# A change to a kernel

A Trainium2 kernel in raw Bass. Each change is traced through the code before it is run; then its result is given, and at the end why.

## The inputs

From the reference program:

~~~python
D_MODEL = 2048
BATCH = 1
SEQ = 256
DEPTH = 1
EPS = 1e-6
BLOCK_Q = 128
CONV_WIDTH = D_MODEL // 2
CONV_GROUPS = 8
CONV_TAPS = 3
FOX_HEAD_DIM = 128
FOX_HEADS = (D_MODEL // 2) // FOX_HEAD_DIM
FOX_WIDTH = FOX_HEADS * FOX_HEAD_DIM
MEM_TOKENS = 256
MEM_HEADS = 4
MEM_HEAD_DIM = (D_MODEL // 2) // MEM_HEADS
MEM_WIDTH = MEM_HEADS * MEM_HEAD_DIM
N_BRANCHES = 3
D_FF = 4 * D_MODEL
IN_COLS = 3 * CONV_WIDTH + 3 * FOX_WIDTH + FOX_HEADS + MEM_WIDTH + N_BRANCHES * D_MODEL
kernel_name = "hybrid_gated_conv_fox_memxattn_block"
_drawn_inputs = setup_inputs
def setup_inputs(seed: int = 0) -> dict:
    key = jax.random.key(seed)
    ks = jax.random.split(key, 20)
    f32 = jnp.float32
    def nrm(k, shape, fan_in):
        return jax.random.normal(k, shape, f32) * (fan_in ** -0.5)
    def gain(k, n):
        return 1.0 + 0.02 * jax.random.normal(k, (n,), f32)
    return {
        "x": jax.random.normal(ks[0], (BATCH, SEQ, D_MODEL), f32),
        "mem": jax.random.normal(ks[1], (BATCH, MEM_TOKENS, D_MODEL), f32),
        "norm1_g": gain(ks[2], D_MODEL),
        "w_in": nrm(ks[3], (D_MODEL, IN_COLS), D_MODEL),
        "b_f": jax.random.uniform(ks[4], (FOX_HEADS,), f32, minval=1.0, maxval=4.0),
        "conv_w": nrm(ks[5], (CONV_TAPS, CONV_WIDTH), CONV_TAPS),
        "fox_q_g": gain(ks[6], FOX_HEAD_DIM),
        "fox_k_g": gain(ks[7], FOX_HEAD_DIM),
        "mem_norm_g": gain(ks[8], D_MODEL),
        "w_mem_kv": nrm(ks[9], (D_MODEL, 2 * MEM_WIDTH), D_MODEL),
        "mem_q_g": gain(ks[10], MEM_HEAD_DIM),
        "mem_k_g": gain(ks[11], MEM_HEAD_DIM),
        "w_conv_out": nrm(ks[12], (CONV_WIDTH, D_MODEL), CONV_WIDTH),
        "w_fox_out": nrm(ks[13], (FOX_WIDTH, D_MODEL), FOX_WIDTH),
        "w_mem_out": nrm(ks[14], (MEM_WIDTH, D_MODEL), MEM_WIDTH),
        "w_out": nrm(ks[15], (D_MODEL, D_MODEL), D_MODEL),
        "norm2_g": gain(ks[16], D_MODEL),
        "w_up": nrm(ks[17], (D_MODEL, D_FF), D_MODEL),
        "w_down": nrm(ks[18], (D_FF, D_MODEL), D_FF),
    }
def setup_inputs(seed=0):
    import zlib
    import numpy as np
    out = dict(_drawn_inputs(seed))
    spreads = {}
    factors = {'norm1_g': 2.925,
     'fox_q_g': 27.696,
     'fox_k_g': 32.698,
     'mem_norm_g': 8.0,
     'mem_q_g': 8.0,
     'mem_k_g': 8.0,
     'norm2_g': 13.016}
    for name, (base, spread) in spreads.items():
        noise = np.random.default_rng([zlib.crc32(name.encode()), seed]).standard_normal(out[name].shape)
        drawn = base * np.exp(spread * noise) if base else spread * noise
        out[name] = __import__('jax').numpy.asarray(drawn.astype(out[name].dtype))
    for name, factor in factors.items():
        out[name] = (out[name] * factor).astype(out[name].dtype)
    return out
~~~

## The kernel

This version passes the check below. Parts that the changes do not touch are left out, as marked.

~~~python
from contextlib import ExitStack
import concourse.bass as bass
from concourse import mybir
F32 = mybir.dt.float32
F32R = mybir.dt.float32r
BF16 = mybir.dt.bfloat16
ALU = mybir.AluOpType
ACT = mybir.ActivationFunctionType
AX_X = mybir.AxisListType.X
P = 128
D = 2048
TOK = 2
KT = D // P
CW = D // 2
EPS = 1e-6
NEG = -1e30
FH, MH = 8, 4
D_FF = 4 * D
COLS = 512
PK = 2
WARM = 32
PPB = KT // PK
HALF = PPB // 2
RING = 4
C_CONV_B, C_CONV_C, C_CONV_V = 0, CW, 2 * CW
C_FQ, C_FK, C_FV = 3 * CW, 4 * CW, 5 * CW
C_F = 6 * CW
C_MQ = C_F + FH
C_GATE = C_MQ + CW
NBC = CW // COLS
NBD = D // COLS
B_KV = 0
B_MQ = B_KV + NBD
B_FQ = B_MQ + NBC
B_FK = B_FQ + NBC
B_FV = B_FK + NBC
B_CC = B_FV + NBC
B_CV = B_CC + NBC
B_CB = B_CV + NBC
B_GATE = B_CB + NBC
B_PROJ = B_GATE + 3 * NBD
B_WO = B_PROJ + 3 * NBD
B_FF = B_WO + NBD
QUARTERS = D_FF // D
B_END = B_FF + 2 * NBD * QUARTERS
def first(b):
    if b <= B_PROJ:
        return PPB * b
    if b <= B_WO:
        return PPB * B_PROJ + HALF * (b - B_PROJ)
    return PPB * B_PROJ + HALF * (B_WO - B_PROJ) + PPB * (b - B_WO)
def end(b):
    return first(b + 1) - 1
def block_of(n):
    return max(b for b in range(B_END) if first(b) <= n)
def by_dve(b):
    if b < B_PROJ:
        return B_CV <= b < B_CB
    return b < B_FF or (b - B_FF) % (2 * NBD) >= NBD
def emptied(b):
    return sum(by_dve(c) == by_dve(b) for c in range(b + 1))
G_MK = 0
G_MQ = G_MK + MH
G_FQ = G_MQ + MH
G_FK = G_FQ + FH // 2
G_CONV = G_FK + FH // 2
G_MERGED = G_CONV + CW // P
G_X2 = G_MERGED + 2 * NBD
G_FF = G_X2 + 2 * NBD
def tr_bank(g):
    return 7 if g < G_CONV else 4 + g % 4
def mem_slot(h):
    return 64 + 8 * h
def fox_slot(h):
    return 96 + 6 * h
MK_SLOT, MQ_SLOT, FQ_SLOT, FK_SLOT = 28, 60, 76, 92
X_AT = 16
F_SLOT = first(B_MQ)
CONV_SLOT = first(B_GATE)
STRAIGHT = 4
def merged_end(j):
    return end(B_PROJ + 3 * j + 2)
def taken_at(b):
    return 17 if b == 0 else end(b) + 3
R_N1, R_NM, R_N2, R_CW = 0, KT, 2 * KT, 3 * KT
R_FQ = R_CW + 3 * (CW // P)
R_FK = R_FQ + 1
R_MQ = R_FK + 1
R_MK = R_MQ + 2
R_WF = R_MK + 2
WF_WIDE = 2 * FH
R_BF = R_WF + KT * FH
R_ALL = R_BF + FH
def head_slot(k):
    return mem_slot(k) if k < MH else fox_slot(k - MH)
def out_chunk(k):
    return FH + 2 * k if k < MH else k - MH
MEM_T_PARTS = (2, 2, 4, 4, 4)
MEM_SPANS = ((0, 256), (256, 512))
FOX_SPANS = ((0, P), (P, 3 * P))
def hi_groups(g):
    return max(0, g - G_MERGED)
class Steps:
    def __init__(self, dve, sem):
        self.dve, self.sem, self.n = dve, sem, 0
    def __call__(self, ins):
        self.n += 1
        ins.then_inc(self.sem, 1)
        self.dve.wait_ge(self.sem, self.n)
def build(nc, t, out):
    ctx = ExitStack()
    with ctx:
        def sb(name, shape, dt):
            return ctx.enter_context(nc.sbuf_tensor(name, shape, dt))
        def two_views(name_a, shape_a, dt_a, name_b, shape_b, dt_b):
            with ExitStack() as once:
                a = once.enter_context(nc.sbuf_tensor(name_a, shape_a, dt_a))
            return a, sb(name_b, shape_b, dt_b)
        def sem(name):
            return ctx.enter_context(nc.semaphore(name))
        raw = [sb(f"raw{i}", [P, PK, COLS], F32) for i in range(RING)]
        whi = [sb(f"whi{i}", [P, PK, COLS], F32R) for i in range(RING)]
        wlo = [sb(f"wlo{i}", [P, PK, COLS], F32R) for i in range(RING)]
        lhs_a = sb("lhs_a", [P, 2, KT, TOK * P], F32R)
        lhs_b = sb("lhs_b", [P, 2, KT, TOK * P], F32R)
        y_parts, conv = two_views("y_parts", [P, 2, CW // P, TOK * P], F32R,
                                  "conv", [P, 2, CW // P, TOK * P], F32)
        act_parts, pool_f = two_views("act_parts", [P, 2, KT, TOK * P], F32R,
                                      "wide", [P, 3 * D * TOK], F32)
        x_sb = sb("x_sb", [P, TOK, D], F32)
        wf_parts, stage = two_views("wf_parts", [P, WF_WIDE * KT + P], F32R,
                                    "stage", [P, TOK, COLS], F32)
        nlf_wide, junk = two_views("nlf_wide", [P, 2, TOK, 2, P], F32R,
                                   "junk", [P, TOK * COLS], F32)
        prob = sb("prob", [P, 520], F32)
        prob_t = sb("prob_t", [P, 512], F32)
        ident = sb("ident", [P, P], F32)
# ... lines 138 to 143 left out
        def small(n):
            at = [next(room) for _ in range(n)][0]
            return sm[:, at:at + n]
# ... lines 147 to 160 left out
        conv_u = conv[:, 0, :, :].rearrange("p c m -> p (c m)")
        conv_b = conv[:, 1, :, :].rearrange("p c m -> p (c m)")
        r_mem, r_x, r_2 = small(2), small(2), small(2)
# ... lines 164 to 172 left out
        bank = [ctx.enter_context(nc.psum_tensor(f"bank{i}", [P, 512], F32)) for i in range(8)]
        scores, p_bank, o_bank = bank[4], bank[5], bank[6]
        landed = [sem(f"landed{i}") for i in range(RING)]
        hi_ready, lo_ready = sem("hi_ready"), sem("lo_ready")
        piece_used = sem("piece_used")
        act_emptied, dve_emptied = sem("act_emptied"), sem("dve_emptied")
# ... lines 179 to 186 left out
        tr_made, tr_hi, tr_taken = sem("tr_made"), sem("tr_hi"), sem("tr_taken")
# ... lines 188 to 200 left out
        norm2_ready = sem("norm2_ready")
        relu_ready, sq_ready = sem("relu_ready"), sem("sq_ready")
        dve_step = sem("dve_step")
# ... lines 204 to 215 left out
        def projection_column(b):
            for at, start in ((B_GATE, C_GATE), (B_CB, C_CONV_B), (B_CV, C_CONV_V),
                              (B_CC, C_CONV_C), (B_FV, C_FV), (B_FK, C_FK), (B_FQ, C_FQ),
                              (B_MQ, C_MQ)):
                if b >= at:
                    return start + COLS * (b - at)
        def source(b):
            if b < B_MQ:
                return w_kv[:, :, COLS * b:COLS * (b + 1)]
            if b < B_PROJ:
                c = projection_column(b)
                return w_in[:, :, c:c + COLS]
            if b < B_WO:
                j, branch = divmod(b - B_PROJ, 3)
                return w_branch[branch][:, :, COLS * j:COLS * (j + 1)]
            j = b - B_WO
            return w_out[:, :, COLS * j:COLS * (j + 1)]
# ... lines 233 to 235 left out
            def load(n, src, base=None):
                if base is not None:
                    sp.wait_ge(lo_ready, base + (n - RING + 1))
                elif n >= RING:
                    sp.wait_ge(lo_ready, n - RING + 1)
                sp.dma_start(raw[n % RING][:], src).then_inc(landed[n % RING], 16)
            def load_block(b):
                for k in range(0, KT if not B_PROJ <= b < B_WO else CW // P, PK):
                    load(first(b) + k // PK, source(b)[:, k:k + PK, :])
# ... lines 245 to 299 left out
        def _(pool):
            pool.memset(ident[:], 0.0).then_inc(zeroed, 1)
            pool.memset(ident_h[:], 0.0).then_inc(zeroed, 1)
            pool.memset(upto_f, 1.0).then_inc(zeroed, 1)
            pool.memset(mask[:], 0.0).then_inc(zeroed, 1)
            pool.wait_ge(zeroed, 4)
            for m in (ident, ident_h):
                pool.affine_select(out=m[:], in_=m[:], compare_op=ALU.not_equal, fill=1.0, base=0,
                                   pattern=[[-1, P]], channel_multiplier=1).then_inc(consts, 1)
            pool.affine_select(out=upto_f[:, 0:P], in_=upto_f[:, 0:P], compare_op=ALU.is_ge, fill=0.0,
                               base=0, pattern=[[1, P]], channel_multiplier=-1).then_inc(consts, 1)
            pool.affine_select(out=mask[:], in_=mask[:], compare_op=ALU.is_ge, fill=NEG, base=0,
                               pattern=[[-1, P]], channel_multiplier=1).then_inc(consts, 1)
            pool.wait_ge(nlf_ready, 1)
            pool.wait_ge(normed, 4)
            for h in range(FH):
                if h >= 2:
                    pool.wait_ge(scores_made, MH + h - 1)
                for tok in range(TOK):
                    wide = nlf[:, FH * tok + h:FH * tok + h + 1].to_broadcast([P, P])
                    hi, lo = nlf_wide[:, h % 2, tok, 0, :], nlf_wide[:, h % 2, tok, 1, :]
                    pool.tensor_copy(hi, wide).then_inc(nlf_upper, 1)
                    pool.wait_ge(nlf_upper, TOK * h + tok + 1)
                    last = pool.tensor_tensor(lo, wide, hi.bitcast(F32), ALU.subtract)
                last.then_inc(nlf_spread, 1)
        @block.scalar
        def _(act):
            def split(n, base=0, base16=0):
                act.wait_ge(landed[n % RING], base16 + 16 * (n // RING + 1))
                if n >= RING:
                    act.wait_ge(piece_used, base + (n - RING + 1))
                act.activation(whi[n % RING][:], raw[n % RING][:], ACT.Copy).then_inc(hi_ready, 1)
            def empty(b, outs, scale, func=ACT.Copy, base=0):
                act.wait_ge(piece_used, base + (end(b) + 1))
                for tok in range(TOK):
                    src = bank[2 * (b % 2) + tok][:]
                    if len(outs[tok].shape) == 3:
                        src = src.rearrange("p (c n) -> p c n", n=P)
                    last = act.activation(outs[tok], src, func, scale=scale[:, tok:tok + 1])
                last.then_inc(act_emptied, 1)
            def by_head(region, c):
                v = region.rearrange("p (c t n) -> p c t n", t=TOK, n=P)
                return [v[:, 4 * c:4 * c + 4, tok, :] for tok in range(TOK)]
            def by_token(region, c):
                return [region[:, tok, COLS * c:COLS * (c + 1)] for tok in range(TOK)]
            def operand_hi(g, dst, k, gain):
                act.wait_ge(tr_made, g + 1)
                for j in range(PK):
                    last = act.activation(dst[:, 0, k + j, :],
                                          bank[tr_bank(g)][:, 256 * j:256 * (j + 1)], ACT.Copy,
                                          scale=col[:, gain + k + j:gain + k + j + 1])
                last.then_inc(tr_hi, 1)
            def square_root(i, n):
                act.wait_ge(var_ready, i + 1)
                act.activation(root[:, 0:n], var[:, 0:n], ACT.Sqrt).then_inc(root_ready, 1)
            def exponentials(k, spans):
                act.wait_ge(max_ready, k + 1)
                if k:
                    act.wait_ge(pt_made, k)
                for i, (a, b) in enumerate(spans):
                    act.activation(prob[:, a:b], scores[:, a:b], ACT.Exp, bias=neg_max[:, i:i + 1],
                                   accum_out=p_sum[:, i:i + 1]).then_inc(exp_done, 1)
            def attention_out_hi(k, chunk, n):
                act.wait_ge(pv_made, k + 1)
                act.activation(lhs_b[:, 0, chunk:chunk + n, :],
                               o_bank[:, 0:256 * n].rearrange("p (c n) -> p c n", c=n),
                               ACT.Copy).then_inc(o_hi, 1)
# ... lines 367 to 369 left out
            def operand_hi_raw(i, dst, k, gain):
                for j in range(PK):
                    last = act.activation(dst[:, 0, k + j, :], raw_t[:, k + j, :], ACT.Copy,
                                          scale=col[:, gain + k + j:gain + k + j + 1])
                last.then_inc(op_hi, 1)
            for n in range(first(B_GATE + STRAIGHT)):
# ... lines 376 to 443 left out
                for c in range(CW // P):
# ... lines 445 to 451 left out
                    if n == s + 4:
                        act.wait_ge(tr_taken, G_CONV + c + 1)
                        act.activation(y_parts[:, 0, c, :], y_sb, ACT.Copy).then_inc(y_hi, 1)
            with act.Fori(0, (B_PROJ - B_GATE - STRAIGHT) // 2) as i:
                n0, b0 = first(B_GATE + STRAIGHT), B_GATE + STRAIGHT
# ... lines 457 to 463 left out
            def plain_hi(g, k, dst, base=0):
                act.wait_ge(tr_made, base + (g + 1))
                act.activation(dst[:, 0, k:k + PK, :],
                               bank[tr_bank(g)][:].rearrange("p (c n) -> p c n", c=PK),
                               ACT.Copy).then_inc(tr_hi, 1)
            def relu(b, q0, k, base=0, baseq=0):
                act.wait_ge(piece_used, base + (end(b) + 1))
                if q0 or k:
                    act.wait_ge(tr_made, baseq + (G_FF + 2 * NBD * q0 + 2 * k))
                for tok in range(TOK):
                    last = act.activation(stage[:, tok, :], bank[2 * (b % 2) + tok][:], ACT.Relu,
                                          scale=r_2[:, tok:tok + 1])
                last.then_inc(act_emptied, 1)
            for n in range(first(B_PROJ), first(B_FF + 2 * NBD)):
# ... lines 478 to 480 left out
                for j in range(NBD):
# ... lines 482 to 485 left out
                    if n == e + 4:
                        act.wait_ge(dve_emptied, emptied(B_WO + j))
                        for tok in range(TOK):
                            if j or tok:
# ... lines 490 to 496 left out
                    e = end(B_FF + j)
                    if n == e + 3:
                        if j == 0:
                            act.wait_ge(norm2_ready, 1)
                        relu(B_FF + j, 0, j)
                    for a in range(2):
                        if n == e + 6 + a:
                            plain_hi(G_FF + 2 * j + a, 4 * j + 2 * a, act_parts)
                if n == end(B_WO + NBD - 1) + 5:
                    square_root(6, 2)
            with act.Fori(0, QUARTERS - 1) as i:
                n0, b0 = first(B_FF + 2 * NBD), B_FF + 2 * NBD
                by_n, by_g = i * (2 * NBD * PPB), i * (2 * NBD)
                for m in range(2 * NBD * PPB):
                    split(n0 + m, base=by_n, base16=i * (8 * NBD * PPB))
                    for k in range(NBD):
                        if m == PPB * k + 10:
                            relu(b0 + k, 1, k, base=by_n, baseq=by_g)
                        for a in range(2):
                            if m == PPB * k + 13 + a:
                                plain_hi(G_FF + 2 * NBD + 2 * k + a, 4 * k + 2 * a, act_parts,
                                          base=by_g)
        @block.vector
        def _(dve):
            step = Steps(dve, dve_step)
            def split(n, base=0):
                dve.wait_ge(hi_ready, base + (n + 1))
                dve.tensor_tensor(wlo[n % RING][:], raw[n % RING][:], whi[n % RING][:].bitcast(F32),
                                  ALU.subtract).then_inc(lo_ready, 1)
            def operand_lo(g, dst, k, gain):
                dve.wait_ge(tr_hi, hi_groups(g) + 1)
                for j in range(PK):
                    last = dve.scalar_tensor_tensor(
                        dst[:, 1, k + j, :], bank[tr_bank(g)][:, 256 * j:256 * (j + 1)],
                        col[:, gain + k + j:gain + k + j + 1],
                        dst[:, 0, k + j, :].bitcast(F32), ALU.mult, ALU.subtract)
                last.then_inc(tr_taken, 1)
            def operand_lo_raw(i, dst, k, gain):
                dve.wait_ge(op_hi, i + 1)
                for j in range(PK):
                    last = dve.scalar_tensor_tensor(dst[:, 1, k + j, :], raw_t[:, k + j, :],
                                                    col[:, gain + k + j:gain + k + j + 1],
                                                    dst[:, 0, k + j, :].bitcast(F32),
                                                    ALU.mult, ALU.subtract)
                last.then_inc(op_ready, 1)
            def plain_lo(g, k, dst, base=0):
                dve.wait_ge(tr_hi, base + (hi_groups(g) + 1))
                dve.tensor_tensor(dst[:, 1, k:k + PK, :],
                                  bank[tr_bank(g)][:].rearrange("p (c n) -> p c n", c=PK),
                                  dst[:, 0, k:k + PK, :].bitcast(F32),
                                  ALU.subtract).then_inc(tr_taken, 1)
            def variance(ss, n, width):
                step(dve.tensor_scalar(var[:, 0:n], ss, 1.0 / width, EPS, ALU.mult, ALU.add))
                dve.sem_inc(var_ready, 1)
            def inverse_root(i, n, dst, done=None):
                dve.wait_ge(root_ready, i + 1)
                a, y, u = var[:, 0:n], inv[:, 0:n], t_1[:, 0:n]
                step(dve.reciprocal(y, root[:, 0:n]))
                step(dve.tensor_tensor(u, y, y, ALU.mult))
                step(dve.tensor_tensor(u, u, a, ALU.mult))
                step(dve.tensor_scalar(u, u, -0.5, 1.5, ALU.mult, ALU.add))
                last = dve.tensor_tensor(dst, y, u, ALU.mult)
                if done is None:
                    step(last)
                else:
                    last.then_inc(done, 1)
                    dve.wait_ge(done, 1)
            def head_squares(b, region, c, dst):
                dve.wait_ge(act_emptied, emptied(b))
                part = region[:, 1024 * c:1024 * (c + 1)]
                step(dve.tensor_tensor(junk[:], part, part, ALU.mult))
                step(dve.tensor_reduce(dst, junk[:].rearrange("p (c n) -> p c n", n=P), AX_X, ALU.add))
            def scale_heads(region, r, halves):
                v = region.rearrange("p (h a t n) -> p a t h n", a=halves, t=TOK, n=P)
                r = r.rearrange("p (h t) -> p t h", t=TOK)
                for a in range(halves):
                    for tok in range(TOK):
                        w = v[:, a, tok]
                        last = dve.tensor_tensor(w, w, r[:, tok].unsqueeze(2).to_broadcast(w.shape),
                                                 ALU.mult)
                last.then_inc(normed, 1)
            def head_taken(g, region, at, gains):
                dve.wait_ge(tr_made, g + 1)
                w = 512 // len(gains)
                for j, gain in enumerate(gains):
                    last = dve.tensor_scalar(region[:, 512 * at + w * j:512 * at + w * (j + 1)],
                                             bank[tr_bank(g)][:, w * j:w * (j + 1)], gain, None,
                                             ALU.mult)
                last.then_inc(tr_taken, 1)
            for n in range(first(B_GATE + STRAIGHT)):
# ... lines 587 to 676 left out
                if n == F_SLOT + 8:
                    dve.wait_ge(exp_ready, 1)
                    dve.tensor_scalar(z_exp, z_exp, 1.0, None, ALU.add).then_inc(one_more, 1)
                if n == F_SLOT + 9:
                    dve.wait_ge(log_ready, 1)
                    dve.scalar_tensor_tensor(nlf, z_neg, 0.0, z_abs, ALU.max,
                                             ALU.add).then_inc(nlf_ready, 1)
                for b in (B_CV, B_CV + 1):
                    if n == taken_at(b):
                        dve.wait_ge(piece_used, end(b) + 1)
                        dve.wait_ge(act_emptied, emptied(B_CV - 1))
                        v = conv_u.rearrange("p (c t n) -> p c t n", t=TOK, n=P)
                        for tok in range(TOK):
                            u = v[:, 4 * (b - B_CV):4 * (b - B_CV) + 4, tok, :]
                            last = dve.scalar_tensor_tensor(
                                u, bank[2 * (b % 2) + tok][:].rearrange("p (c n) -> p c n", n=P),
                                r_x[:, tok:tok + 1], u, ALU.mult, ALU.mult)
                        last.then_inc(dve_emptied, 1)
                for k in range(MH + FH):
                    s = head_slot(k)
# ... lines 697 to 723 left out
                for c in range(CW // P):
# ... lines 725 to 736 left out
                    if n == s + 4:
                        dve.wait_ge(y_hi, c + 1)
                        dve.tensor_tensor(y_parts[:, 1, c, :], y_sb, y_parts[:, 0, c, :].bitcast(F32),
                                          ALU.subtract).then_inc(y_lo, 1)
                        dve.wait_ge(y_lo, c + 1)
            with dve.Fori(0, (B_PROJ - B_GATE - STRAIGHT) // 2) as i:
                for j in range(2 * PPB):
                    split(first(B_GATE + STRAIGHT) + j, base=i * (2 * PPB))
            def add_to_x(b, j, base=0, basee=0):
                dve.wait_ge(piece_used, base + (end(b) + 1))
                dve.wait_ge(dve_emptied, basee + (emptied(b) - 1))
                for tok in range(TOK):
                    v = x_sb[:, tok, COLS * j:COLS * (j + 1)]
                    last = dve.tensor_tensor(v, bank[2 * (b % 2) + tok][:], v, ALU.add)
                last.then_inc(dve_emptied, 1)
            def square(count, base=0):
                dve.wait_ge(act_emptied, base + count)
                dve.tensor_tensor(stage[:], stage[:], stage[:], ALU.mult).then_inc(sq_ready, 1)
            for n in range(first(B_PROJ), first(B_FF + 2 * NBD)):
                split(n)
                for j in range(NBD):
                    for branch in range(3):
                        b = B_PROJ + 3 * j + branch
                        if n != taken_at(b):
                            continue
                        dve.wait_ge(piece_used, end(b) + 1)
                        dve.wait_ge(act_emptied, emptied(B_PROJ - 1))
                        if branch == 0 and j:
                            dve.wait_ge(tr_made, G_MERGED + 2 * j)
                        for tok in range(TOK):
                            gate = gates[:, tok, D * branch + COLS * j:D * branch + COLS * (j + 1)]
                            src, dst = bank[2 * (b % 2) + tok][:], stage[:, tok, :]
# ... lines 769 to 784 left out
                    if n == taken_at(B_FF + j):
                        square(emptied(B_FF + j))
                    for a in range(2):
                        if n == end(B_FF + j) + 6 + a:
                            plain_lo(G_FF + 2 * j + a, 4 * j + 2 * a, act_parts)
# ... lines 790 to 797 left out
                if n == e + 6:
                    inverse_root(6, 2, r_2, norm2_ready)
            with dve.Fori(0, QUARTERS - 1) as i:
                n0, b0 = first(B_FF + 2 * NBD), B_FF + 2 * NBD
                by_n, by_g, by_b = i * (2 * NBD * PPB), i * (2 * NBD), i * NBD
                for m in range(2 * NBD * PPB):
# ... lines 804 to 806 left out
                    for k in range(NBD):
                        if m == PPB * k + 10:
                            square(emptied(b0 + k), base=by_b)
                        for a in range(2):
                            if m == PPB * k + 13 + a:
                                plain_lo(G_FF + 2 * NBD + 2 * k + a, 4 * k + 2 * a, act_parts,
                                          base=by_g)
                        if m == PPB * (NBD + k) + 10:
                            add_to_x(b0 + NBD + k, k, base=by_n, basee=by_b)
            dve.wait_ge(piece_used, end(B_END - 1) + 1)
            dve.wait_ge(dve_emptied, emptied(B_END - 1) - 1)
            for tok in range(TOK):
                v = x_sb[:, tok, D - COLS:D]
                dve.tensor_tensor(v, bank[2 * ((B_END - 1) % 2) + tok][:], v,
                                  ALU.add).then_inc(tail_ready, 1)
        @block.tensor
        def _(pe):
            def products(n, b, k, lhs, tiles, base=0):
                pe.wait_ge(lo_ready, base + (n + 1))
                hi, lo = whi[n % RING], wlo[n % RING]
                for kk in range(PK):
                    for tok in range(TOK):
                        s = slice(P * tok, P * (tok + 1))
                        dst = bank[2 * (b % 2) + tok][:]
                        for i, (part, w) in enumerate(((1, hi), (0, hi), (0, lo))):
                            last = pe.matmul(dst, lhs[:, part, k + kk, s], w[:, kk, :],
                                             start=(k + kk == 0 and i == 0),
                                             stop=(k + kk == tiles - 1 and i == 2))
                last.then_inc(piece_used, 1)
            def bank_free(b, base_a=0, base_d=0):
                if b < 2:
                    return
                if by_dve(b - 2):
                    pe.wait_ge(dve_emptied, base_d + emptied(b - 2))
                else:
                    pe.wait_ge(act_emptied, base_a + emptied(b - 2))
            def transposes(g, sources, base=0):
                for i, src in enumerate(sources):
                    last = pe.transpose(bank[tr_bank(g)][:, P * i:P * (i + 1)], src, ident[:])
                last.then_inc(tr_made, 1)
            def token_tiles(src, k):
                return [src[:, tok, P * (k + j):P * (k + j + 1)] for j in range(PK) for tok in range(TOK)]
            def head_tiles(region, at):
                return [region[:, 512 * at + P * i:512 * at + P * (i + 1)] for i in range(4)]
            def fp32_sum(dst, pairs):
                for i, (a, b) in enumerate(pairs):
                    last = pe.matmul(dst, a, b, start=(i == 0), stop=(i == len(pairs) - 1))
                return last
            def memory_scores(h):
                for tok in range(TOK):
                    last = fp32_sum(scores[:, 256 * tok:256 * (tok + 1)],
                                    [(mq_sb[:, 512 * h + 256 * c + P * tok:512 * h + 256 * c + P * (tok + 1)],
                                      mk_sb[:, 512 * h + 256 * c:512 * h + 256 * (c + 1)])
                                     for c in range(2)])
                last.then_inc(scores_made, 1)
# ... lines 862 to 973 left out
            for m in range(first(B_PROJ), first(B_FF + 2 * NBD)):
                b = block_of(m)
                for j in range(NBD):
                    for e, ready, count, g, src, k0 in (
                            (merged_end(j), merged_ready, j + 1, G_MERGED, stage, 0),
                            (end(B_WO + j), dve_emptied, emptied(B_WO + j), G_X2, x_sb, NBD * j),
                            (end(B_FF + j), sq_ready, j + 1, G_FF, stage, 0)):
                        for a in range(2):
                            if m == e + 3 + a:
                                pe.wait_ge(ready, count)
                                pe.wait_ge(tr_taken, g + 2 * j + a - 3)
                                transposes(g + 2 * j + a, token_tiles(src, k0 + PK * a))
                if m == first(b):
                    bank_free(b)
                if b < B_WO:
# ... lines 989 to 996 left out
                if b == B_WO:
                    pe.wait_ge(tr_taken, G_MERGED + piece + 1)
                if b == B_FF:
                    pe.wait_ge(tr_taken, G_X2 + piece + 1)
                if b == B_FF + NBD:
                    pe.wait_ge(tr_taken, G_FF + piece + 1)
                lhs = lhs_a if b < B_FF else lhs_b if b < B_FF + NBD else act_parts
                products(m, b, PK * piece, lhs, KT)
            with pe.Fori(0, QUARTERS - 1) as i:
                n0, b0, g0 = first(B_FF + 2 * NBD), B_FF + 2 * NBD, G_FF + 2 * NBD
                by_n, by_g, by_b = i * (2 * NBD * PPB), i * (2 * NBD), i * NBD
                for m in range(2 * NBD * PPB):
                    b, k = divmod(m, PPB)
                    for j in range(NBD):
                        for a in range(2):
                            if m == PPB * j + 10 + a:
                                pe.wait_ge(sq_ready, by_b + (NBD + j + 1))
                                pe.wait_ge(tr_taken, by_g + (g0 + 2 * j + a - 3))
                                transposes(g0 + 2 * j + a, token_tiles(stage, PK * a))
                    if k == 0:
                        bank_free(b0 + b, base_a=by_b, base_d=by_b)
                    if b == NBD:
                        pe.wait_ge(tr_taken, by_g + (g0 + k + 1))
                    products(n0 + m, b0 + b, PK * k, lhs_b if b < NBD else act_parts, KT, base=by_n)
_INS = ["x", "mem", "x_t", "mem_t", "cols", "w_in", "w_mem_kv", "w_conv_out", "w_fox_out",
        "w_mem_out", "w_out", "w_up", "w_down"]
def tiles(a):
    return a.reshape(-1, P, a.shape[-1]).transpose(1, 0, 2).reshape(P, -1)
def kernel(**inputs):
# ... lines 1026 to 1039 left out
    for name in _INS:
        a = np.ascontiguousarray(inputs[name])
        arrays[f"in_{name}"] = a
        aps[name] = nc.dram_tensor(f"in_{name}", a.shape, mybir.dt.from_np(a.dtype),
                                   kind="ExternalInput").ap()
    out = nc.dram_tensor("out", inputs["x"].shape, F32, kind="ExternalOutput").ap()
# ... lines 1046 to 1048 left out
~~~

## The check

Each version is built for the chip and then run in the instruction-level simulator with its race detector on. The run must end, and the outputs must be finite and agree with the reference within bounds. A version can fail by a data race, a semaphore race, a deadlock, NaN or inf, wrong values, a read of memory that it has not written, or a refusal by the build. The simulator fills memory that was never written with NaN and refuses most reads of bytes that still belong to an earlier tile. The race detector takes semaphore waits and drains, with what follows from them, as order. Queue order serves between TensorE's matmuls and transposes, except in the row-tile case below; on another engine it does not order a compute instruction's write after an earlier compute instruction's read, whatever the distance. It also counts as data races, when nothing orders them, two engines on one PSUM bank and 32-partition quadrant, reads included; two matmuls from different row tiles of one tiling mode into one bank and quadrant; and two Pool instructions in which different Q7 cores both read or both write the same 16 partitions, the cores being counted from each operand's start partition. A wait on an engine's compute instruction covers its earlier compute instructions. Most reads of SBUF or PSUM bytes last written under another tensor's name are refused, padding included.

## Change 1, to the kernel above

~~~diff
--- before.py
+++ after.py
@@ -54,9 +54,22 @@
 def block_of(n):
     return max(b for b in range(B_END) if first(b) <= n)
 def by_dve(b):
-    if b < B_PROJ:
-        return B_CV <= b < B_CB
-    return b < B_FF or (b - B_FF) % (2 * NBD) >= NBD
+    return b >= B_PROJ or B_CV <= b < B_CB
+def banks_of(b):
+    if b < B_FF:
+        at = 4 if b == B_WO + NBD - 1 else 2 * (b % 2)
+        return [at, at + 1]
+    j = (b - B_FF) % (2 * NBD)
+    if j < NBD:
+        return [4 * (j % 2) + i for i in range(4)]
+    return [2 * (j - NBD), 2 * (j - NBD) + 1]
+def banks_before(b):
+    if b < B_FF:
+        return b - 2
+    j = (b - B_FF) % (2 * NBD)
+    if b < B_FF + 2:
+        return B_WO + 2 + j
+    return b - (3, 2, 2, 2, 2, 3, 3, 4)[j]
 def emptied(b):
     return sum(by_dve(c) == by_dve(b) for c in range(b + 1))
 G_MK = 0
@@ -68,7 +81,7 @@
 G_X2 = G_MERGED + 2 * NBD
 G_FF = G_X2 + 2 * NBD
 def tr_bank(g):
-    return 7 if g < G_CONV else 4 + g % 4
+    return 7 if g < G_CONV else 4 + g % 4 if g < G_X2 else 6 + g % 2
 def mem_slot(h):
     return 64 + 8 * h
 def fox_slot(h):
@@ -122,7 +135,8 @@
         whi = [sb(f"whi{i}", [P, PK, COLS], F32R) for i in range(RING)]
         wlo = [sb(f"wlo{i}", [P, PK, COLS], F32R) for i in range(RING)]
         lhs_a = sb("lhs_a", [P, 2, KT, TOK * P], F32R)
-        lhs_b = sb("lhs_b", [P, 2, KT, TOK * P], F32R)
+        lhs_b_sb = sb("lhs_b", [P, KT, 2, TOK * P], F32R)
+        lhs_b = lhs_b_sb[:].rearrange("p k a m -> p a k m")
         y_parts, conv = two_views("y_parts", [P, 2, CW // P, TOK * P], F32R,
                                   "conv", [P, 2, CW // P, TOK * P], F32)
         act_parts, pool_f = two_views("act_parts", [P, 2, KT, TOK * P], F32R,
@@ -158,6 +172,8 @@
         upto_f = stage[:, 1, 0:2 * P]
         f_rows = stage[:, 1, 0:TOK * P]
         f_sum = stage[:, 1, TOK * P:TOK * P + FH]
+        r_row, ones, r_diag = prob[:, 0:TOK * P], prob_t[:, 0:P], prob_t[:, P:P + TOK * P]
+        z_up = stage[:, :, :].rearrange("p h (c m) -> p h c m", c=PK)
         conv_u = conv[:, 0, :, :].rearrange("p c m -> p (c m)")
         conv_b = conv[:, 1, :, :].rearrange("p c m -> p (c m)")
         r_mem, r_x, r_2 = small(2), small(2), small(2)
@@ -170,7 +186,8 @@
         neg_max, p_sum, p_inv = small(2), small(2), small(2)
         ss_two = small(2)
         q_gain = small(3)
-        bank = [ctx.enter_context(nc.psum_tensor(f"bank{i}", [P, 512], F32)) for i in range(8)]
+        bank_all = ctx.enter_context(nc.psum_tensor("bank", [P, 8, 512], F32))
+        bank = [bank_all[:, i, :] for i in range(8)]
         scores, p_bank, o_bank = bank[4], bank[5], bank[6]
         landed = [sem(f"landed{i}") for i in range(RING)]
         hi_ready, lo_ready = sem("hi_ready"), sem("lo_ready")
@@ -199,7 +216,9 @@
         pad_ready, y_hi, y_lo = sem("pad_ready"), sem("y_hi"), sem("y_lo")
         merged_ready, x2_ready = sem("merged_ready"), sem("x2_ready")
         norm2_ready = sem("norm2_ready")
-        relu_ready, sq_ready = sem("relu_ready"), sem("sq_ready")
+        diag_ready, r_row_made, r_row_ready = sem("diag_ready"), sem("r_row_made"), sem("r_row_ready")
+        cross_ready, u_ready, sq_made = sem("cross_ready"), sem("u_ready"), sem("sq_made")
+        act_hi, act_ready = sem("act_hi"), sem("act_ready")
         dve_step = sem("dve_step")
         tail_ready, stored = sem("tail_ready"), sem("stored")
         w_in = t["w_in"].rearrange("(k p) n -> p k n", p=P)
@@ -332,7 +351,7 @@
             def empty(b, outs, scale, func=ACT.Copy, base=0):
                 act.wait_ge(piece_used, base + (end(b) + 1))
                 for tok in range(TOK):
-                    src = bank[2 * (b % 2) + tok][:]
+                    src = bank[banks_of(b)[tok]]
                     if len(outs[tok].shape) == 3:
                         src = src.rearrange("p (c n) -> p c n", n=P)
                     last = act.activation(outs[tok], src, func, scale=scale[:, tok:tok + 1])
@@ -464,16 +483,22 @@
             def plain_hi(g, k, dst, base=0):
                 act.wait_ge(tr_made, base + (g + 1))
                 act.activation(dst[:, 0, k:k + PK, :],
-                               bank[tr_bank(g)][:].rearrange("p (c n) -> p c n", c=PK),
+                               bank[tr_bank(g)].rearrange("p (c n) -> p c n", c=PK),
                                ACT.Copy).then_inc(tr_hi, 1)
-            def relu(b, q0, k, base=0, baseq=0):
-                act.wait_ge(piece_used, base + (end(b) + 1))
-                if q0 or k:
-                    act.wait_ge(tr_made, baseq + (G_FF + 2 * NBD * q0 + 2 * k))
-                for tok in range(TOK):
-                    last = act.activation(stage[:, tok, :], bank[2 * (b % 2) + tok][:], ACT.Relu,
-                                          scale=r_2[:, tok:tok + 1])
-                last.then_inc(act_emptied, 1)
+            def cross_out(i, b, h, base=0, basep=0):
+                at = banks_of(b)[2 * h]
+                if h == 0:
+                    act.wait_ge(piece_used, base + (end(b) + 1))
+                if i >= 2:
+                    act.wait_ge(act_ready, basep + (i - 1))
+                act.activation(z_up[:, h], bank_all[:, at:at + 2, TOK * P:],
+                               ACT.Copy).then_inc(cross_ready, 1)
+            def square_hi(i, k, base=0):
+                u = stage[:, i % 2, :]
+                act.wait_ge(u_ready, base + (i + 1))
+                act.activation(u, u, ACT.Square).then_inc(sq_made, 1)
+                act.wait_ge(sq_made, base + (i + 1))
+                act.activation(act_parts[:, 0, k:k + PK, :], z_up[:, i % 2], ACT.Copy).then_inc(act_hi, 1)
             for n in range(first(B_PROJ), first(B_FF + 2 * NBD)):
                 split(n)
                 if n == taken_at(B_PROJ - 1):
@@ -494,28 +519,27 @@
                     for a in range(2):
                         if n == e + 6 + a:
                             operand_hi(G_X2 + 2 * j + a, lhs_b, 4 * j + 2 * a, R_N2)
-                    e = end(B_FF + j)
-                    if n == e + 3:
-                        if j == 0:
-                            act.wait_ge(norm2_ready, 1)
-                        relu(B_FF + j, 0, j)
-                    for a in range(2):
-                        if n == e + 6 + a:
-                            plain_hi(G_FF + 2 * j + a, 4 * j + 2 * a, act_parts)
+                    for h in range(2):
+                        if n == end(B_FF + j) + 3 + h:
+                            cross_out(2 * j + h, B_FF + j, h)
+                        if n == end(B_FF + j) + 5 + h:
+                            square_hi(2 * j + h, 4 * j + 2 * h)
                 if n == end(B_WO + NBD - 1) + 5:
                     square_root(6, 2)
+                if n == end(B_WO + NBD - 1) + 9:
+                    act.wait_ge(r_row_made, 1)
+                    act.activation(r_row, bank[5][:, 0:TOK * P], ACT.Copy).then_inc(r_row_ready, 1)
             with act.Fori(0, QUARTERS - 1) as i:
                 n0, b0 = first(B_FF + 2 * NBD), B_FF + 2 * NBD
-                by_n, by_g = i * (2 * NBD * PPB), i * (2 * NBD)
+                by_n, by_pair = i * (2 * NBD * PPB), i * (2 * NBD)
                 for m in range(2 * NBD * PPB):
                     split(n0 + m, base=by_n, base16=i * (8 * NBD * PPB))
                     for k in range(NBD):
-                        if m == PPB * k + 10:
-                            relu(b0 + k, 1, k, base=by_n, baseq=by_g)
-                        for a in range(2):
-                            if m == PPB * k + 13 + a:
-                                plain_hi(G_FF + 2 * NBD + 2 * k + a, 4 * k + 2 * a, act_parts,
-                                          base=by_g)
+                        for h in range(2):
+                            if m == PPB * k + 10 + h:
+                                cross_out(2 * NBD + 2 * k + h, b0 + k, h, base=by_n, basep=by_pair)
+                            if m == PPB * k + 12 + h:
+                                square_hi(2 * NBD + 2 * k + h, 4 * k + 2 * h, base=by_pair)
         @block.vector
         def _(dve):
             step = Steps(dve, dve_step)
@@ -542,7 +566,7 @@
             def plain_lo(g, k, dst, base=0):
                 dve.wait_ge(tr_hi, base + (hi_groups(g) + 1))
                 dve.tensor_tensor(dst[:, 1, k:k + PK, :],
-                                  bank[tr_bank(g)][:].rearrange("p (c n) -> p c n", c=PK),
+                                  bank[tr_bank(g)].rearrange("p (c n) -> p c n", c=PK),
                                   dst[:, 0, k:k + PK, :].bitcast(F32),
                                   ALU.subtract).then_inc(tr_taken, 1)
             def variance(ss, n, width):
@@ -689,7 +713,7 @@
                         for tok in range(TOK):
                             u = v[:, 4 * (b - B_CV):4 * (b - B_CV) + 4, tok, :]
                             last = dve.scalar_tensor_tensor(
-                                u, bank[2 * (b % 2) + tok][:].rearrange("p (c n) -> p c n", n=P),
+                                u, bank[banks_of(b)[tok]].rearrange("p (c n) -> p c n", n=P),
                                 r_x[:, tok:tok + 1], u, ALU.mult, ALU.mult)
                         last.then_inc(dve_emptied, 1)
                 for k in range(MH + FH):
@@ -747,11 +771,22 @@
                 dve.wait_ge(dve_emptied, basee + (emptied(b) - 1))
                 for tok in range(TOK):
                     v = x_sb[:, tok, COLS * j:COLS * (j + 1)]
-                    last = dve.tensor_tensor(v, bank[2 * (b % 2) + tok][:], v, ALU.add)
+                    last = dve.tensor_tensor(v, bank[banks_of(b)[tok]], v, ALU.add)
                 last.then_inc(dve_emptied, 1)
-            def square(count, base=0):
-                dve.wait_ge(act_emptied, base + count)
-                dve.tensor_tensor(stage[:], stage[:], stage[:], ALU.mult).then_inc(sq_ready, 1)
+            def relu(i, b, h, base=0):
+                at = banks_of(b)[2 * h]
+                dve.wait_ge(cross_ready, base + (i + 1))
+                step(dve.tensor_tensor(z_up[:, h], bank_all[:, at:at + 2, 0:TOK * P], z_up[:, h], ALU.add))
+                if h:
+                    dve.sem_inc(dve_emptied, 1)
+                dve.scalar_tensor_tensor(z_up[:, h], z_up[:, h], 0.0,
+                                         r_row.unsqueeze(1).to_broadcast([P, PK, TOK * P]),
+                                         ALU.max, ALU.mult).then_inc(u_ready, 1)
+            def act_lo(i, k, base=0):
+                dve.wait_ge(act_hi, base + (i + 1))
+                dve.tensor_tensor(act_parts[:, 1, k:k + PK, :], z_up[:, i % 2],
+                                  act_parts[:, 0, k:k + PK, :].bitcast(F32),
+                                  ALU.subtract).then_inc(act_ready, 1)
             for n in range(first(B_PROJ), first(B_FF + 2 * NBD)):
                 split(n)
                 for j in range(NBD):
@@ -765,7 +800,7 @@
                             dve.wait_ge(tr_made, G_MERGED + 2 * j)
                         for tok in range(TOK):
                             gate = gates[:, tok, D * branch + COLS * j:D * branch + COLS * (j + 1)]
-                            src, dst = bank[2 * (b % 2) + tok][:], stage[:, tok, :]
+                            src, dst = bank[banks_of(b)[tok]], stage[:, tok, :]
                             if branch == 0:
                                 step(dve.tensor_tensor(dst, src, gate, ALU.mult))
                             else:
@@ -782,11 +817,13 @@
                     for a in range(2):
                         if n == end(B_WO + j) + 6 + a:
                             operand_lo(G_X2 + 2 * j + a, lhs_b, 4 * j + 2 * a, R_N2)
-                    if n == taken_at(B_FF + j):
-                        square(emptied(B_FF + j))
-                    for a in range(2):
-                        if n == end(B_FF + j) + 6 + a:
-                            plain_lo(G_FF + 2 * j + a, 4 * j + 2 * a, act_parts)
+                    for h in range(2):
+                        if n == end(B_FF + j) + 3 + h:
+                            if j == 0 and h == 0:
+                                dve.wait_ge(r_row_ready, 1)
+                            relu(2 * j + h, B_FF + j, h)
+                        if n == end(B_FF + j) + 6 + h:
+                            act_lo(2 * j + h, 4 * j + 2 * h)
                     if n == taken_at(B_FF + NBD + j):
                         add_to_x(B_FF + NBD + j, j)
                 e = end(B_WO + NBD - 1)
@@ -795,29 +832,34 @@
                     step(dve.tensor_reduce(ss_two, ss_2.rearrange("p (t n) -> p t n", t=TOK), AX_X,
                                            ALU.add))
                     variance(ss_two, 2, D)
+                if n == e + 5:
+                    step(dve.memset(ones, 1.0))
                 if n == e + 6:
                     inverse_root(6, 2, r_2, norm2_ready)
+                    for tok in range(TOK):
+                        last = dve.tensor_scalar(r_diag[:, P * tok:P * (tok + 1)], ident[:],
+                                                 r_2[:, tok:tok + 1], None, ALU.mult)
+                    last.then_inc(diag_ready, 1)
             with dve.Fori(0, QUARTERS - 1) as i:
                 n0, b0 = first(B_FF + 2 * NBD), B_FF + 2 * NBD
-                by_n, by_g, by_b = i * (2 * NBD * PPB), i * (2 * NBD), i * NBD
+                by_n, by_b = i * (2 * NBD * PPB), i * (2 * NBD)
                 for m in range(2 * NBD * PPB):
                     split(n0 + m, base=by_n)
                     if m == 2:
                         add_to_x(b0 - 1, NBD - 1, base=by_n, basee=by_b)
                     for k in range(NBD):
-                        if m == PPB * k + 10:
-                            square(emptied(b0 + k), base=by_b)
-                        for a in range(2):
-                            if m == PPB * k + 13 + a:
-                                plain_lo(G_FF + 2 * NBD + 2 * k + a, 4 * k + 2 * a, act_parts,
-                                          base=by_g)
+                        for h in range(2):
+                            if m == PPB * k + 10 + h:
+                                relu(2 * NBD + 2 * k + h, b0 + k, h, base=by_b)
+                            if m == PPB * k + 13 + h:
+                                act_lo(2 * NBD + 2 * k + h, 4 * k + 2 * h, base=by_b)
                         if m == PPB * (NBD + k) + 10:
                             add_to_x(b0 + NBD + k, k, base=by_n, basee=by_b)
             dve.wait_ge(piece_used, end(B_END - 1) + 1)
             dve.wait_ge(dve_emptied, emptied(B_END - 1) - 1)
             for tok in range(TOK):
                 v = x_sb[:, tok, D - COLS:D]
-                dve.tensor_tensor(v, bank[2 * ((B_END - 1) % 2) + tok][:], v,
+                dve.tensor_tensor(v, bank[banks_of(B_END - 1)[tok]], v,
                                   ALU.add).then_inc(tail_ready, 1)
         @block.tensor
         def _(pe):
@@ -827,19 +869,31 @@
                 for kk in range(PK):
                     for tok in range(TOK):
                         s = slice(P * tok, P * (tok + 1))
-                        dst = bank[2 * (b % 2) + tok][:]
+                        dst = bank[banks_of(b)[tok]]
                         for i, (part, w) in enumerate(((1, hi), (0, hi), (0, lo))):
                             last = pe.matmul(dst, lhs[:, part, k + kk, s], w[:, kk, :],
                                              start=(k + kk == 0 and i == 0),
                                              stop=(k + kk == tiles - 1 and i == 2))
                 last.then_inc(piece_used, 1)
+            def up_products(n, b, k, base=0):
+                pe.wait_ge(lo_ready, base + (n + 1))
+                hi, lo = whi[n % RING], wlo[n % RING]
+                for kk in range(PK):
+                    for i, at in enumerate(banks_of(b)):
+                        w = slice(P * i, P * (i + 1))
+                        pe.matmul(bank[at].rearrange("p (a m) -> p a m", a=2), hi[:, kk, w],
+                                  lhs_b_sb[:, k + kk, :, :], start=(k + kk == 0), stop=False)
+                        last = pe.matmul(bank[at][:, TOK * P:], lo[:, kk, w], lhs_b[:, 0, k + kk, :],
+                                         start=False, stop=(k + kk == KT - 1))
+                last.then_inc(piece_used, 1)
             def bank_free(b, base_a=0, base_d=0):
                 if b < 2:
                     return
-                if by_dve(b - 2):
-                    pe.wait_ge(dve_emptied, base_d + emptied(b - 2))
+                before = b - 2 if b < B_FF else banks_before(b)
+                if by_dve(before):
+                    pe.wait_ge(dve_emptied, base_d + emptied(before))
                 else:
-                    pe.wait_ge(act_emptied, base_a + emptied(b - 2))
+                    pe.wait_ge(act_emptied, base_a + emptied(before))
             def transposes(g, sources, base=0):
                 for i, src in enumerate(sources):
                     last = pe.transpose(bank[tr_bank(g)][:, P * i:P * (i + 1)], src, ident[:])
@@ -976,15 +1030,22 @@
                 for j in range(NBD):
                     for e, ready, count, g, src, k0 in (
                             (merged_end(j), merged_ready, j + 1, G_MERGED, stage, 0),
-                            (end(B_WO + j), dve_emptied, emptied(B_WO + j), G_X2, x_sb, NBD * j),
-                            (end(B_FF + j), sq_ready, j + 1, G_FF, stage, 0)):
+                            (end(B_WO + j), dve_emptied, emptied(B_WO + j), G_X2, x_sb, NBD * j)):
                         for a in range(2):
                             if m == e + 3 + a:
                                 pe.wait_ge(ready, count)
-                                pe.wait_ge(tr_taken, g + 2 * j + a - 3)
+                                pe.wait_ge(tr_taken, g + 2 * j + a - (3 if g < G_X2 else 1))
                                 transposes(g + 2 * j + a, token_tiles(src, k0 + PK * a))
+                if m == end(B_WO + NBD - 1) + 7:
+                    pe.wait_ge(diag_ready, 1)
+                    pe.wait_ge(dve_emptied, emptied(B_WO + NBD - 1))
+                    pe.matmul(bank[5][:, 0:TOK * P], ones, r_diag, start=True,
+                              stop=True).then_inc(r_row_made, 1)
                 if m == first(b):
                     bank_free(b)
+                    if b == B_FF + 1:
+                        pe.wait_ge(tr_taken, G_FF)
+                        pe.wait_ge(r_row_ready, 1)
                 if b < B_WO:
                     branch = (b - B_PROJ) % 3
                     if m == first(B_PROJ):
@@ -999,25 +1060,24 @@
                 if b == B_FF:
                     pe.wait_ge(tr_taken, G_X2 + piece + 1)
                 if b == B_FF + NBD:
-                    pe.wait_ge(tr_taken, G_FF + piece + 1)
-                lhs = lhs_a if b < B_FF else lhs_b if b < B_FF + NBD else act_parts
-                products(m, b, PK * piece, lhs, KT)
+                    pe.wait_ge(act_ready, piece + 1)
+                if B_FF <= b < B_FF + NBD:
+                    up_products(m, b, PK * piece)
+                else:
+                    products(m, b, PK * piece, lhs_a if b < B_FF else act_parts, KT)
             with pe.Fori(0, QUARTERS - 1) as i:
-                n0, b0, g0 = first(B_FF + 2 * NBD), B_FF + 2 * NBD, G_FF + 2 * NBD
-                by_n, by_g, by_b = i * (2 * NBD * PPB), i * (2 * NBD), i * NBD
+                n0, b0 = first(B_FF + 2 * NBD), B_FF + 2 * NBD
+                by_n, by_b = i * (2 * NBD * PPB), i * (2 * NBD)
                 for m in range(2 * NBD * PPB):
                     b, k = divmod(m, PPB)
-                    for j in range(NBD):
-                        for a in range(2):
-                            if m == PPB * j + 10 + a:
-                                pe.wait_ge(sq_ready, by_b + (NBD + j + 1))
-                                pe.wait_ge(tr_taken, by_g + (g0 + 2 * j + a - 3))
-                                transposes(g0 + 2 * j + a, token_tiles(stage, PK * a))
                     if k == 0:
-                        bank_free(b0 + b, base_a=by_b, base_d=by_b)
+                        bank_free(b0 + b, base_d=by_b)
                     if b == NBD:
-                        pe.wait_ge(tr_taken, by_g + (g0 + k + 1))
-                    products(n0 + m, b0 + b, PK * k, lhs_b if b < NBD else act_parts, KT, base=by_n)
+                        pe.wait_ge(act_ready, by_b + (2 * NBD + k + 1))
+                    if b < NBD:
+                        up_products(n0 + m, b0 + b, PK * k, base=by_n)
+                    else:
+                        products(n0 + m, b0 + b, PK * k, act_parts, KT, base=by_n)
 _INS = ["x", "mem", "x_t", "mem_t", "cols", "w_in", "w_mem_kv", "w_conv_out", "w_fox_out",
         "w_mem_out", "w_out", "w_up", "w_down"]
 def tiles(a):
~~~

### Trace

1. Hunks in order.
 - `by_dve`: every block from 30 up is emptied by DVE. `banks_of` and `banks_before` are new. `tr_bank` gives banks 6 and 7 from `G_X2` on.
 - `lhs_b`: a permuted view of `lhs_b_sb`, laid out [P, KT, 2, 256].
 - `r_row` lies in `prob`, `ones` and `r_diag` lie in `prob_t`, and `z_up` views `stage`.
 - `bank` becomes slices of one PSUM tensor [P, 8, 512].
 - Semaphores: `relu_ready` and `sq_ready` go; eight come, from `diag_ready` to `act_ready`.
 - ACT: `cross_out` and `square_hi` replace `relu`/`plain_hi` in the FF part; an `r_row` copy is added.
 - DVE: `relu` and `act_lo` replace `square`/`plain_lo`; `ones` and `r_diag` are written; `by_b` goes from 4 to 8 per trip.
 - PE: `up_products`, the `r_row` matmul, new bank waits; the FF transposes are gone.

2. Constants: NBD=4, PPB=8, B_PROJ=30, B_WO=42, B_FF=46, B_END=78, first(46)=320, first(54)=384. Groups: G_MERGED=24, G_X2=32, G_FF=40. `Fori` over the quarters makes 3 trips of 64 pieces.

3. Do the bank predecessors hold?
 - Up blocks take banks 0-3, 4-7, 0-3, 4-7; down blocks take 0-1, 2-3, 4-5, 6-7.
 - The table (3,2,2,2,2,3,3,4) sends j=0 to the previous j=5, j=1 to the previous j=7, j=2 to j=0, j=3 to j=1, j=4 and j=5 to j=2, j=6 and j=7 to j=3. Each covers the last users of its banks, because DVE empties in block order.
 - For block 46 the predecessor is 44 (banks 0-1), with 43 (2-3) before it; for 47 it is 45 (banks 4-5). The extra waits `tr_taken` >= 40 and `r_row_ready` >= 1 cover banks 6-7 and bank 5. The map is sound.

4. Is bank 4-5 free for block 45? Merged groups 24..31 used banks 4-7, and `if b == B_WO: pe.wait_ge(tr_taken, G_MERGED + piece + 1)` reaches 32 at piece 7. Closed. X2 groups alternate 6 and 7, and the wait `g + 2*j + a - 1` asks that the group two back be taken.

5. Does the `r_row` chain finish? With e=319, DVE adds block 45 at n=322. ACT takes the root at 324. DVE makes `r_2` and `r_diag` at 325. PE multiplies at m=326 after `diag_ready`. ACT copies at 328. PE at m=328 waits `r_row_ready`. ACT may split up to m+3, so each party can reach its step. `diag_ready` is a later DVE instruction than the `ones` memset, and its wait covers that. The matmul of ones with the diagonal puts r_2 of each token on every partition, which is the wanted row.

6. Is `up_products` legal and right? The moving operand is [128, 2, 256], 512 columns, one bank; stationary and moving are both F32R. The first matmul has start at k+kk=0 and sets all 512 columns; the second adds into columns 256 and up with start=False. Columns 0-255 never see stop=True, but the Trainium skill's PSUM page says `last_mm` has no observable effect on hardware. A read over two banks is allowed by the skill's advanced-details page.

7. Stage reuse: `cross_out(i)` for i>=2 waits `act_ready` >= i-1, which follows `act_lo(i-2)`, itself after `act_hi`. All readers of slot i%2 are covered. The in-place `Square` is followed by `act.wait_ge(sq_made, base + (i + 1))`. ACT reads banks 0-1, then DVE after `cross_ready`; ACT's next read is banks 2-3. No bank is shared at that moment.

8. Counts per trip: `cross_ready`, `u_ready`, `sq_made`, `act_hi` and `act_ready` rise by 8 each, matching `by_pair` and `by_b`. `dve_emptied` rises 4 by `relu` and 4 by `add_to_x`, again 8. The straight part leaves 8 pairs, and the loop begins at `2 * NBD`.

9. One more wait sits in the loop: `step(...)` inside `relu`. `Steps.__call__` does `self.n += 1`, `ins.then_inc(self.sem, 1)`, then `self.dve.wait_ge(self.sem, self.n)`. Does that count follow the trips? `with dve.Fori(0, QUARTERS - 1) as i:` traces its body once, and every other wait there carries a base made from `i`. `step` has no base. Let S be the count before the loop. The body holds 4 x 2 = 8 calls, with waits for S+1 to S+8.

10. Trip 0: the first add brings `dve_step` to S+1 and the wait holds properly; by the end the value is S+8. Trip 1: the first add is issued and the wait asks for S+1, already exceeded, so it passes at once. The same goes for the other seven, and for trip 2. Before the change this loop held only `split`, `square` and `add_to_x`, none with `step`.

11. What then follows the unguarded add? `dve.scalar_tensor_tensor(z_up[:, h], z_up[:, h], 0.0, ...)` reads and rewrites the bytes the add is writing. No other wait stands between them: for h=0 they are adjacent, and for h=1 only `dve.sem_inc(dve_emptied, 1)` intervenes. The Trainium skill's Vector engine page states that the DVE's per-op DRAIN does not make a same-engine read after write safe and that AWS's compiler treats it as needing a semaphore.

12. For h=1 the `sem_inc` also runs on the sequencer before the add has finished, so `bank_free` for the block after next may let PE write banks the add still reads. That is the same fault's second face; PE normally arrives much later, but nothing orders it.

13. Deadlock elsewhere: in the straight part `act_ready` >= 8 is asked at m=359 and `act_lo(7)` stands at n=358; in the loop the last `act_lo` is at m=38 and is asked at m=39. Down products of one quarter are finished before `square_hi` overwrites `act_parts`, through the `piece_used` wait in `cross_out`. These hold.

14. Forecast: the banks, counts, arithmetic and chain hold through the straight part and trip 0. From trip 1 on, the `step` wait in `relu` is stale, so the add into `z_up` and the in-place operation after it are unordered on every schedule. The detector should report a data race on `stage`; values might even come out right, and the semaphore itself has a single incrementing engine, so a semaphore race ranks below.

Verdict before the run: it fails with a data race (chance of passing: 5 in 100).

### Result

The version failed with a data race.

~~~text
RaceCondition: Single-core race (core 0)
READ(stage) without proper synchronization with prior op WRITE(stage) which is DVE instruction #869, but this READ is only synchronized with DVE instructions through #865.
Prior Instruction I-4874 : DVE TensorTensor wait:S[cross_ready]>=R[DVE_tmp_4871] out=[dt.float32@stage_set:[[1024, 128], [1, 512]]] in=[dt.float32@bank_set:[[4096, 128], [512, 2], [1, 256]], dt.float32@stage_set:[[1024, 128], [1, 512]]] op=AluOpType.add  update:S[dve_step]++1
Current Instruction I-4876 : DVE TensorScalarPtr wait:S[dve_step]>=151 out=[dt.float32@stage_set:[[1024, 128], [1, 512]]] in=[dt.float32@stage_set:[[1024, 128], [1, 512]], 0, dt.float32@prob_set:[[520, 128], [0, 2], [1, 256]]] op0=AluOpType.max reverse0=False op1=AluOpType.mult reverse1=False apply_transpose=False is_tensor_scalar_addr=False is_scalar_tensor_tensor=True is_tensor_tensor_scan=False negate_second_output=False  update:S[u_ready]++1
~~~

## Trying a fix

Steps 9 to 11 found this: I-4874 is the add in `relu`, and `S[dve_step]>=151` on I-4876 is `step`'s trip-blind wait, leaving DVE covered only through #865, short of #869. A repair can use a trip-based count.

~~~diff
--- before.py
+++ after.py
@@ -219,4 +219,5 @@
         diag_ready, r_row_made, r_row_ready = sem("diag_ready"), sem("r_row_made"), sem("r_row_ready")
         cross_ready, u_ready, sq_made = sem("cross_ready"), sem("u_ready"), sem("sq_made")
+        halves_summed = sem("halves_summed")
         act_hi, act_ready = sem("act_hi"), sem("act_ready")
         dve_step = sem("dve_step")
@@ -777,5 +778,7 @@
                 at = banks_of(b)[2 * h]
                 dve.wait_ge(cross_ready, base + (i + 1))
-                step(dve.tensor_tensor(z_up[:, h], bank_all[:, at:at + 2, 0:TOK * P], z_up[:, h], ALU.add))
+                dve.tensor_tensor(z_up[:, h], bank_all[:, at:at + 2, 0:TOK * P], z_up[:, h],
+                                  ALU.add).then_inc(halves_summed, 1)
+                dve.wait_ge(halves_summed, base + (i + 1))
                 if h:
                     dve.sem_inc(dve_emptied, 1)
~~~

`halves_summed` rises once per `relu`: 8 in the straight part, 8 per trip. The wait for `base + (i + 1)` therefore names exactly the add just issued, and `dve.sem_inc(dve_emptied, 1)` now follows the finished bank reads. No deadlock arises, since the add precedes its own wait. The cost is one more semaphore. The remaining risk is a fault in trips 1 and 2, or in the final values, that the race hid. Chance of passing: 88 in 100.

The patched version passed the check.

The patched version passed, so the prediction held: no further fault showed in trips 1 and 2 or in the values. The patch cures the fault, because each `halves_summed` count belongs to one add in every trip. It gives up no overlap that was safe and no part of the change; its one added wait stands where `step` already waited. No other printed `Fori` body calls `step`. The patched version was not run on a chip.

## Why change 1 failed

By the check's rule queue order does not serve on DVE, so a read after a write needs a wait that covers the write, or a drain between them. Before the change the printed DVE loop bodies called nothing that uses `step`; its printed calls stood in unrolled code, where `self.n` and `dve_step` rise together.

By the page that step 11 names, a chip could read stale bytes here too; the failed version was not run on a chip.

The trace in hindsight. The trace's forecast was right, and steps 9 to 11 decided it.

Step 10 is false in "held only `split`, `square` and `add_to_x`": the old loop also called `plain_lo`, which has no `step` either.

Step 12 is false in "nothing orders it". PE also waits `lo_ready` before it writes: block j=2 starts at m=16, and the DVE `split` for m=16 comes after the `relu` at m=11. By the check's rule, a wait on that split covers the earlier add. The other reuses have at least that margin (19 before 24, 27 before 32, 35 before 48).

The patched version is clean with the bank map, the `r_row` chain and the other counts of steps 3 to 8 unchanged.

To carry over. When a helper that waits on a count kept in Python is called inside a `Fori` body, check that its wait grows with the loop index by what each trip adds to the semaphore. If the wait stays fixed and the semaphore only rises, every trip after the first finds it already met.
